# A change to a kernel

A Trainium2 kernel in raw Bass. Each change is traced through the code before it is run; then its result is given, and at the end why.

## The inputs

From the reference program:

~~~python
D_MODEL = 1024
BATCH = 1
SEQ = 256
DEPTH = 1
N_META = 16
EPS = 1e-6
MLA_HEADS = 8
Q_LORA = 384
KV_LORA = 256
QK_NOPE = 64
QK_ROPE = 32
V_DIM = 64
ROPE_BASE = 10000.0
Q_BLOCK = 128
LRU_WIDTH = D_MODEL
LRU_BLOCKS = 8
LRU_BW = LRU_WIDTH // LRU_BLOCKS
CONV_WIDTH = 4
LRU_C = 8.0
N_EXPERTS = 32
TOP_K = 4
D_FF = D_MODEL
SWIGLU_ALPHA = 1.702
SWIGLU_LIMIT = 7.0
EXPERT_BLOCK = 128
OFF_CQ = 0
OFF_CKV = OFF_CQ + Q_LORA
OFF_KR = OFF_CKV + KV_LORA
OFF_RX = OFF_KR + QK_ROPE
OFF_RG = OFF_RX + LRU_WIDTH
OFF_GATE = OFF_RG + LRU_WIDTH
D_IN = OFF_GATE + 2 * D_MODEL
kernel_name = 'hybrid_mla_rglru_moe_meta'
_drawn_inputs = setup_inputs
def setup_inputs(seed: int = 0) -> dict:
    key = jax.random.key(seed)
    ks = jax.random.split(key, 32)
    f32 = jnp.float32
    def nrm(k, shape, scale):
        return jax.random.normal(k, shape, f32) * scale
    def gain(k, shape):
        return 1.0 + 0.01 * jax.random.normal(k, shape, f32)
    L = DEPTH
    a0 = jax.random.uniform(ks[13], (L, LRU_WIDTH), f32, 0.9, 0.999)
    return {
        'x': nrm(ks[0], (BATCH, SEQ, D_MODEL), 1.0),
        'meta_tokens': nrm(ks[1], (N_META, D_MODEL), 1.0),
        'norm_mix_g': gain(ks[2], (L, D_MODEL)),
        'w_in': nrm(ks[3], (L, D_MODEL, D_IN), D_MODEL ** -0.5),
        'b_gate': nrm(ks[4], (L, 2 * D_MODEL), 0.02),
        'q_norm_g': gain(ks[5], (L, Q_LORA)),
        'w_uq': nrm(ks[6], (L, Q_LORA, MLA_HEADS * (QK_NOPE + QK_ROPE)), Q_LORA ** -0.5),
        'kv_norm_g': gain(ks[7], (L, KV_LORA)),
        'w_ukv': nrm(ks[8], (L, KV_LORA, MLA_HEADS * (QK_NOPE + V_DIM)), KV_LORA ** -0.5),
        'w_ao': nrm(ks[9], (L, MLA_HEADS * V_DIM, D_MODEL), (MLA_HEADS * V_DIM) ** -0.5),
        'conv_w': nrm(ks[10], (L, CONV_WIDTH, LRU_WIDTH), CONV_WIDTH ** -0.5),
        'conv_b': nrm(ks[11], (L, LRU_WIDTH), 0.02),
        'w_rg_a': nrm(ks[12], (L, LRU_BLOCKS, LRU_BW, LRU_BW), LRU_BW ** -0.5),
        'b_rg_a': nrm(ks[14], (L, LRU_WIDTH), 0.02),
        'w_rg_x': nrm(ks[15], (L, LRU_BLOCKS, LRU_BW, LRU_BW), LRU_BW ** -0.5),
        'b_rg_x': nrm(ks[16], (L, LRU_WIDTH), 0.02),
        'rg_lambda': jnp.log(a0) - jnp.log1p(-a0),
        'w_ro': nrm(ks[17], (L, LRU_WIDTH, D_MODEL), LRU_WIDTH ** -0.5),
        'w_out': nrm(ks[18], (L, D_MODEL, D_MODEL), D_MODEL ** -0.5),
        'norm_ffn_g': gain(ks[19], (L, D_MODEL)),
        'w_router': nrm(ks[20], (L, D_MODEL, N_EXPERTS), D_MODEL ** -0.5),
        'b_router': nrm(ks[21], (L, N_EXPERTS), 0.01),
        'w_up': nrm(ks[22], (L, N_EXPERTS, D_MODEL, 2 * D_FF), D_MODEL ** -0.5),
        'b_up': nrm(ks[23], (L, N_EXPERTS, 2 * D_FF), 0.02),
        'w_down': nrm(ks[24], (L, N_EXPERTS, D_FF, D_MODEL), D_FF ** -0.5),
        'b_down': nrm(ks[25], (L, N_EXPERTS, D_MODEL), 0.02),
        'norm_final_g': gain(ks[26], (D_MODEL,)),
    }
def setup_inputs(seed=0):
    import zlib
    import numpy as np
    out = dict(_drawn_inputs(seed))
    spreads = {}
    factors = {'b_gate': 3.245,
     'q_norm_g': 4.503,
     'kv_norm_g': 3.686,
     'b_rg_a': 33.802,
     'b_rg_x': 13.977,
     'b_up': 5.218,
     'b_down': 20.99,
     'norm_final_g': 176.431,
     'conv_b': 3.084,
     'norm_ffn_g': 3.097,
     'b_router': 4.33}
    for name, (base, spread) in spreads.items():
        noise = np.random.default_rng([zlib.crc32(name.encode()), seed]).standard_normal(out[name].shape)
        drawn = base * np.exp(spread * noise) if base else spread * noise
        out[name] = __import__('jax').numpy.asarray(drawn.astype(out[name].dtype))
    for name, factor in factors.items():
        out[name] = (out[name] * factor).astype(out[name].dtype)
    return out
~~~

## The kernel

This version passes the check below. Parts that the changes do not touch are left out, as marked.

~~~python
import math
from contextlib import ExitStack
import numpy as np
import concourse.bass as bass
from concourse import mybir
F32 = mybir.dt.float32
I32 = mybir.dt.int32
ALU = mybir.AluOpType
ACT = mybir.ActivationFunctionType
AX_X = mybir.AxisListType.X
P = 128
D = 1024
N_META = 16
SEQ = 256
T = SEQ + N_META
# ... lines 16 to 23 left out
E = 32
TOP_K = 4
F = 1024
# ... lines 27 to 31 left out
OFF_RG = OFF_RX + D
OFF_GATE = OFF_RG + D
KT = D // P
QT = Q_LORA // P
KVT = KV_LORA // P
TT = SEQ // P
# ... lines 38 to 42 left out
CAP = 64
BLOCKS = SEQ // CAP
UNROLL = 4
GROUPS = E // UNROLL
# ... lines 47 to 49 left out
NCOL = E * BLOCKS + UNROLL
VEC_ROWS = [("norm_mix_g", 8), ("q_norm_g", 3), ("kv_norm_g", 2), ("b_gate", 16), ("conv_w", 32),
# ... lines 52 to 58 left out
CA = {}
_n = 0
for _name, _w in (("ones", 128), ("ident", 128), ("mask", 272), ("rot", 32), ("cos", T), ("sin", T)):
# ... lines 62 to 64 left out
CB = {}
_n = 0
for _name, _w in (("upper", 128), ("slot_id", 128), ("pick", NCOL), ("block_base", NCOL)):
# ... lines 68 to 70 left out
def constants():
# ... lines 72 to 86 left out
    b[:, slice(*CB["upper"])] = np.triu(np.ones((P, P), np.float32), 1)
    b[:, slice(*CB["slot_id"])] = np.arange(P) % CAP
    n = np.arange(NCOL)
    b[:2 * E, slice(*CB["pick"])] = (n[None, :] % E == np.arange(2 * E)[:, None] % E)
    b[:, slice(*CB["block_base"])] = CAP * (n // E)
    return a, b
def mixer_loads():
# ... lines 94 to 97 left out
    for p in range(5):
        loads += [("in", OFF_GATE + D + 256 * p, 256)] if p < 4 else []
# ... lines 100 to 106 left out
def load_width(kind, w):
    return {"in": KT * w, "ro": KT * w, "uq": QT * w, "ukv": KVT * w, "ao": 4 * w, "out": 2 * D, "gates": 4 * P}[kind]
# ... lines 109 to 120 left out
def layer(nc, x_in, xT_in, vec_in, ca_in, cb_in, w_mix,
          norm_ffn_g, w_router, b_router, w_exp, b_up, b_down, norm_final_g, out):
    with ExitStack() as ctx:
        def sb(name, shape, dt=F32):
            return ctx.enter_context(nc.sbuf_tensor(name, shape, dt))
        def sem(name):
            return ctx.enter_context(nc.semaphore(name))
        ring = sb("ring", [P, SLOTS, SLOT])
        X = sb("X", [P, TT, D])
# ... lines 130 to 134 left out
        ps = ctx.enter_context(nc.psum_tensor("ps", [P, 8, 512], F32))
        at = [0]
        def view(n, start=None):
            a = at[0] if start is None else start
            if start is None:
                at[0] += n
            assert a + n <= WORK, (a, n)
            return work[:, a:a + n]
        xnT = view(KT * T).rearrange("p (k t) -> p k t", k=KT)
# ... lines 144 to 147 left out
        cq = view(QT * SEQ).rearrange("p (k t) -> p k t", k=QT)
        ckv_at = at[0]
        ckv = view(KVT * T).rearrange("p (k t) -> p k t", k=KVT)
        oT = view(4 * SEQ).rearrange("p (k t) -> p k t", k=4)
        rg_at = at[0]
        rxp = view(2 * (T + 3)).rearrange("p (k t) -> p k t", k=2)
        xc = view(2 * T).rearrange("p (k t) -> p k t", k=2)
        tr = view(2 * T).rearrange("p (k t) -> p k t", k=2)
        ti = view(2 * T).rearrange("p (k t) -> p k t", k=2)
        av = view(2 * T).rearrange("p (k t) -> p k t", k=2)
        th = view(2 * T).rearrange("p (k t) -> p k t", k=2)
        xg = view(2 * SEQ).rearrange("p (k t) -> p k t", k=2)
        ug = view(2 * SEQ).rearrange("p (k t) -> p k t", k=2)
        gel_at = at[0]
        gel = view(KT * SEQ).rearrange("p (k t) -> p k t", k=KT)
        PT = view(2 * 384, cq_at).rearrange("p (b k q) -> p b k q", b=2, k=3)
        S = view(2 * T, ckv_at).rearrange("p (b t) -> p b t", b=2)
        xT = view(KT * T, rg_at).rearrange("p (k t) -> p k t", k=KT)
        sqq = view(QT * SEQ, rg_at + 4 * D - 768).rearrange("p (k t) -> p k t", k=QT)
        sqk = view(KVT * T, cq_at + 1312).rearrange("p (k t) -> p k t", k=KVT)
        rq = view(SEQ, rg_at + 1100)
        rk = view(T, rg_at + 1100 + SEQ)
# ... lines 170 to 176 stand in the diff
        xn2 = view(TT * D).rearrange("p (i d) -> p i d", i=TT)
        gfin = view(D)
        posm = view(TT * NCOL).rearrange("p (i n) -> p i n", i=TT)
        gate = view(TT * NCOL).rearrange("p (i n) -> p i n", i=TT)
        lg = view(TT * E).rearrange("p (i e) -> p i e", i=TT)
        selm = view(TT * E).rearrange("p (i e) -> p i e", i=TT)
        tmp = view(6 * E).rearrange("p (k e) -> p k e", k=6)
        assert at[0] <= q_at + HEADS * SEQ
        at[0] = q_at + HEADS * SEQ
        gffn = view(D)
        wr = view(KT * E).rearrange("p (k e) -> p k e", k=KT)
        brt = view(E)
        cb = view(NCB)
        bup = view(F)
        xeT = view(2 * KT * P).rearrange("p (b k t) -> p b k t", b=2, k=KT)
        assert at[0] <= ckv_at + KVT * T
        at[0] = ckv_at + KVT * T
        sel = view(2 * CAP).rearrange("p (b t) -> p b t", b=2)
        pick = view(TT * P).rearrange("p (i u t) -> p i u t", i=TT, u=2)
        gpick = view(TT * P).rearrange("p (i t) -> p i t", i=TT)
        gpickT = view(2 * TT * P).rearrange("p (b i t) -> p b i t", b=2, i=TT)
        hg = view(512)
# ... lines 199 to 207 left out
        sqf = view(TT * D, hT_at).rearrange("p (i d) -> p i d", i=TT)
        flag_i = sb("flag_i", [1, 1], I32)
        ident = ca[:, slice(*CA["ident"])]
        ones = ca[:, slice(*CA["ones"])]
# ... lines 212 to 216 left out
        slot_id = cb[:, slice(*CB["slot_id"])]
        pick_e = cb[:, slice(*CB["pick"])]
        block_base = cb[:, slice(*CB["block_base"])]
        def v(name, i):
            c = VEC_AT[name] + i
            return vec[:, c:c + 1]
# ... lines 223 to 236 left out
        epsc = col(1)
        mx = col(2)
        nmx = col(2)
        sm = col(2)
        rsm = col(2)
        ss2 = col(2)
        rs2 = col(2)
        top8 = col(16)
        nm1 = col(2)
        ngt = col(2)
        esum = col(2)
        cmax = col(2)
        ssf = col(2)
        ssh = col(4)
        rsf = col(2)
        slot_loaded = [sem(f"slot_loaded{s}") for s in range(SLOTS)]
        weights_used = sem("weights_used")
        const_in, vec_in_s, x_in_s = (
            sem(n) for n in ("const_in", "vec_in_s", "x_in_s"))
        xT_in_s = [sem(f"xT_in{c}") for c in range(4)]
        moe_in, bdn_in, gfin_in = (
            sem(n) for n in ("moe_in", "bdn_in", "gfin_in"))
        dve_chain = sem("dve_chain")
        softplus_in, sp_exp, hc_ready, consts_set = (
# ... lines 261 to 266 stand in the diff
        lora_std, lora_ready, krot_done, qrot_done, rope_ready = (
            sem(n) for n in ("lora_std", "lora_ready", "krot_done", "qrot_done", "rope_ready"))
        scores_done, scores_read, rowmax_ready, exp_done, probs_ready = (
            sem(n) for n in ("scores_done", "scores_read", "rowmax_ready", "exp_done", "probs_ready"))
        probsT_done, probsT_ready, attn_done, attn_ready = (
            sem(n) for n in ("probsT_done", "probsT_ready", "attn_done", "attn_ready"))
        conv_ready, gelu_arg, gelu_tanh, gelu_free, lru_tanh = (
            sem(n) for n in ("conv_ready", "gelu_arg", "gelu_tanh", "gelu_free", "lru_tanh"))
        lru_arg, lru_sqrt, recurrence_done = (
            sem(n) for n in ("lru_arg", "lru_sqrt", "recurrence_done"))
        branch_done, branch_read, out_done, h_half, h_sumsq = (
            sem(n) for n in ("branch_done", "branch_read", "out_done", "h_half", "h_sumsq"))
        h_var, h_std, xn2_ready = (
            sem(n) for n in ("h_var", "h_std", "xn2_ready"))
        wr_ready, hT_done, hT_ready, hT_ready2, logits_done = (
            sem(n) for n in ("wr_ready", "hT_done", "hT_ready", "hT_ready2", "logits_done"))
        mask_ready, gexp_done, pos_done, pos_done_read, gate_ready = (
            sem(n) for n in ("mask_ready", "gexp_done", "pos_done", "pos_done_read", "gate_ready"))
        gateT_done, flag_ready, pick_ready, route_ready = (
            sem(n) for n in ("gateT_done", "flag_ready", "pick_ready", "route_ready"))
        y_zeroed, gather_done, xeT_ready = (
            sem(n) for n in ("y_zeroed", "gather_done", "xeT_ready"))
        gpickT_done, gpickT_ready, hidden_read, glu_ready, sig_done = (
            sem(n) for n in ("gpickT_done", "gpickT_ready", "hidden_read", "glu_ready", "sig_done"))
        lin_ready, act_ready, actT_done, actT_ready, y_ready = (
            sem(n) for n in ("lin_ready", "act_ready", "actT_done", "actT_ready", "y_ready"))
        scat_done, scat_added = (
            sem(n) for n in ("scat_done", "scat_added"))
        last_scat, last_added, f_sumsq, f_var, f_std = (
            sem(n) for n in ("last_scat", "last_added", "f_sumsq", "f_var", "f_std"))
        fin_ready, out_stored = (
            sem(n) for n in ("fin_ready", "out_stored"))
# ... lines 299 to 322 left out
        def _(spe):
            for c in (0, 2):
                spe.dma_start(xT[:, 2 * c:2 * c + 2, :], xT_in[:, 2 * c:2 * c + 2, :]).then_inc(xT_in_s[c], 16)
# ... lines 326 to 355 left out
        def _(pool):
            pool.wait_ge(attn_ready, NU)
            pool.dma_start(gffn, norm_ffn_g[0:1, :].broadcast_to([P, D])).then_inc(moe_in, 16)
            pool.dma_start(wr, w_router[0].rearrange("(k p) e -> p k e", p=P)).then_inc(moe_in, 16)
            pool.dma_start(brt, b_router[0:1, :].broadcast_to([P, E])).then_inc(moe_in, 16)
            pool.dma_start(cb, cb_in[:, :]).then_inc(moe_in, 16)
            for b in range(2):
                pool.dma_start(bup[E * b:E * b + E, :], b_up[0, :, F * b:F * b + F]).then_inc(moe_in, 16)
            pool.wait_ge(y_zeroed, 1)
            for c in range(2):
                pool.dma_start(y[CAP * c:CAP * c + E, :], b_down[0, :, 512 * c:512 * c + 512]).then_inc(bdn_in, 16)
            pool.wait_ge(h_half, 2 * TT)
            pool.dma_start(gfin, norm_final_g.rearrange("(a d) -> a d", a=1).broadcast_to([P, D])).then_inc(gfin_in, 16)
        @block.tensor
        def _(pe):
# ... lines 371 to 381 left out
                return ring[:, slot_of(n), :].rearrange("p (k n) -> p k n", k=k)
            load_at = {}
            for n, (kind, a, w) in enumerate(LOADS):
                load_at[(kind, a)] = n
            def begin(job):
                n = JOB[job]
                if n >= 3:
                    pe.wait_ge(proj_read, n - 2)
                return n % 3
            def in_cols(c):
                for (kind, a), n in load_at.items():
                    if kind == "in" and a <= c < a + LOADS[n][2]:
                        return n, c - a, LOADS[n][2]
            def project(job, c, width, lo, hi, part=0, last=False):
                n, o, w = in_cols(c)
                wait_load(n)
                b = begin(job)
                wv = ring[:, slot_of(n), 0:KT * w].rearrange("p (k n) -> p k n", k=KT)
                for k in range(KT):
                    ins = nc.tensor.matmul(ps[part:part + width, b, 0:hi - lo], wv[:, k, o:o + width],
                                           xnT[:, k, lo:hi], start=(k == 0), stop=(k == KT - 1))
                    if k == 0:
                        settle(ins)
# ... lines 405 to 416 stand in the diff
                pe.wait_ge(xn_ready, k + 1)
                for i in range(2):
                    ins = nc.tensor.matmul(ps[:, i, 0:SEQ], wv[:, k, P * i:P * i + P], xnT[:, k, N_META:T],
                                           start=(k == 0), stop=(k == KT - 1))
                    if k == KT - 1:
                        ins.then_inc(proj_done, 1)
            owed[0] += 1
            project(("cq", 2), OFF_CQ + 2 * P, P, N_META, T)
            for i in range(KVT):
                project(("ckv", i), OFF_CKV + P * i, P, 0, T, last=(i == 0))
            project(("kr", 0), OFF_KR, ROPE, 0, T, part=NOPE, last=True)
            project(("rx", 0), OFF_RX, P, 0, T)
            project(("rx", 1), OFF_RX + P, P, 0, T, last=True)
            pe.wait_ge(const_in, 16)
            pe.wait_ge(lora_sq, 2)
            for k in range(QT):
                ins = nc.tensor.matmul(ps[:, 4, 0:SEQ], ones, sqq[:, k, :], start=(k == 0), stop=(k == QT - 1))
            ins.then_inc(lora_sum, 1)
            for k in range(KVT):
                ins = nc.tensor.matmul(ps[:, 5, 0:T], ones, sqk[:, k, :], start=(k == 0), stop=(k == KVT - 1))
            ins.then_inc(lora_sum, 1)
            pe.wait_ge(proj_read, JOB[("kr", 0)] + 1)
            nc.tensor.matmul(ps[NOPE:QD, 6, 0:T], rotm, kh[NOPE:QD, 0, :], start=True, stop=True).then_inc(krot_done, 1)
# ... lines 440 to 562 left out
            for p in range(4):
                for i in (2 * p, 2 * p + 1):
                    project(("gr", i), OFF_GATE + D + P * i, P, N_META, T, last=(i % 2 == 1))
# ... lines 566 to 593 left out
            def router(i):
                pe.wait_ge(hT_ready, i + 1)
                for k in range(KT):
                    if k == 4:
                        pe.wait_ge(hT_ready2, i + 1)
                    ins = nc.tensor.matmul(ps[:, i, 0:E], hT[:, i, k, :], wr[:, k, :], start=(k == 0), stop=(k == KT - 1))
                ins.then_inc(logits_done, 1)
            pe.wait_ge(proj_read, len(jobs))
            pe.wait_ge(branch_read, 15)
            for i in range(TT):
                for r in range(4):
                    n = load_at[("out", 2 * r)]
                    if i == 0:
                        wait_load(n)
                        if r == 3:
                            pe.wait_ge(branch_read, 16)
                    wv = wslot(n, 2)
                    for k in range(2):
                        for c in range(2):
                            ins = nc.tensor.matmul(ps[:, 2 * i + c, :], mT[:, 2 * r + k, P * i:P * i + P],
                                                   wv[:, k, 512 * c:512 * c + 512],
                                                   start=(r == 0 and k == 0), stop=(r == 3 and k == 1))
                            if i == 0 and k == 0 and c == 0:
                                settle(ins)
                    if i == 1:
                        ins.then_inc(weights_used, 1)
                        if r == 2:
                            turn_h(0)
                if i == 0:
                    ins.then_inc(out_done, 1)
            pe.wait_ge(wr_ready, 1)
# ... lines 625 to 637 stand in the diff
                        ins = nc.tensor.matmul(ps[:, 2 + h, P * j:P * j + P], xn2[:, i, P * (4 * h + j):P * (4 * h + j) + P],
                                               pick[:, i, :, :], start=(i == 0), stop=(i == TT - 1))
                ins.then_inc(gather_done, 1)
            def turn_route(bank, o):
# ... lines 642 to 652 stand in the diff
                    ins = nc.tensor.matmul(ps[:, 6 + c, :], gpickT[CAP * c:CAP * c + CAP, (u + 1) % 2, i, :],
                                           y[CAP * c:CAP * c + CAP, :], start=True, stop=True)
                ins.then_inc(scat_done, 1)
            pe.wait_ge(xn2_ready, TT)
            pe.wait_ge(pick_ready, 1)
            gather(0)
            gather(1)
            pe.wait_ge(gate_ready, 1)
            for i in range(TT):
# ... lines 662 to 670 stand in the diff
                    n = it * UNROLL + u
                    w0 = u * PER_EXPERT
                    def loaded(m):
                        s = (M0 + m) % SLOTS
                        before = sum(16 for q in range(s, M0, SLOTS))
                        pe.wait_ge(slot_loaded[s], it * (16 * UNROLL * PER_EXPERT // SLOTS) + (before + 16 * (m // SLOTS + 1)))
                        return s
                    for k in range(KT):
                        if u % 2 == 0 and k % 4 == 0:
                            pe.wait_ge(xeT_ready, n + (k // 4 + 1))
                        if k % SPAN == 0:
                            s = loaded(w0 + k)
                        for q in range(4):
                            c, b = q % 2, q // 2
                            ins = nc.tensor.matmul(ps[CAP * c:CAP * c + CAP, b, :], xeT[:, u // 2, k, CAP * (u % 2):CAP * (u % 2) + CAP],
                                                   ring[:, s + k % SPAN, 512 * q:512 * q + 512], start=False, stop=(k == KT - 1))
                        if k % SPAN == SPAN - 1:
                            ins.then_inc(weights_used, SPAN)
                        if k == 1:
                            pe.wait_ge(y_ready, n + 1)
                            scatter(u, 0, it)
                    if u % 2 == 0:
# ... lines 693 to 695 left out
                    pe.wait_ge(route_ready, n + 2)
                    pe.wait_ge(hidden_read, n + 1)
                    up_bias((u + 1) % 2)
# ... lines 699 to 706 left out
                    for t in range(4):
# ... lines 708 to 710 left out
                        for k in range(2):
                            f = 2 * t + k
                            g, j = f // 4, f % 4
                            for c in range(2):
                                ins = nc.tensor.matmul(ps[CAP * c:CAP * c + CAP, 5, :], actT[:, j, CAP * g:CAP * g + CAP],
# ... lines 716 to 721 left out
                experts(it)
            with pe.If(over > 0):
                with pe.Fori(1, BLOCKS) as j:
                    with pe.Fori(0, GROUPS) as i:
                        experts(j * GROUPS + i)
                pe.wait_ge(y_ready, BLOCKS * E + 1)
                pe.wait_ge(scat_added, TT * BLOCKS * E + 1)
            pe.wait_ge(y_ready, E + 1)
            pe.wait_ge(scat_added, TT * E + 1)
            for i in range(TT):
                for c in range(2):
                    nc.tensor.matmul(ps[:, (6 if i == 0 else 4) + c, :], gpickT[CAP * c:CAP * c + CAP, 1, i, :],
                                     y[CAP * c:CAP * c + CAP, :], start=True, stop=True).then_inc(last_scat, 1)
        @block.scalar
        def _(act):
            for c in (1, 3):
                act.dma_start(xT[:, 2 * c:2 * c + 2, :], xT_in[:, 2 * c:2 * c + 2, :]).then_inc(xT_in_s[c], 16)
            act.dma_start(vec[:, :], vec_in[:, :]).then_inc(vec_in_s, 16)
            act.dma_start(ca[:, P:], ca_in[:, P:]).then_inc(const_in, 16)
            act.wait_ge(consts_set, 1)
            nc.scalar.activation(dummy, dummy, ACT.Sqrt)
            for c in (0, 2):
# ... lines 744 to 750 stand in the diff
                n = JOB[job]
                kind, i = job
                b = n % 3
                act.wait_ge(proj_done, n + 1)
                if kind == "cq":
                    ins = nc.scalar.activation(cq[:, i, :], ps[:, b, 0:SEQ], ACT.Copy)
                elif kind == "ckv":
                    ins = nc.scalar.activation(ckv[:, i, :], ps[:, b, 0:T], ACT.Copy)
                elif kind == "kr":
                    ins = nc.scalar.activation(kh[NOPE:QD, 0, :], ps[NOPE:QD, b, 0:T], ACT.Copy)
                elif kind == "rx":
                    if i == 0:
                        act.wait_ge(xs_read, 1)
                    if i >= 2:
                        act.wait_ge(conv_ready, i - 1)
                    ins = nc.scalar.activation(rxp[:, i % 2, CONV - 1:], ps[:, b, 0:T], ACT.Copy)
                elif kind == "q":
                    ins = nc.scalar.activation(qh[0:QD, i, :], ps[0:QD, b, 0:SEQ], ACT.Copy)
                elif kind == "k":
                    nc.scalar.activation(kh[0:NOPE, 2 * i, :], ps[0:NOPE, b, 0:T], ACT.Copy)
                    ins = nc.scalar.activation(kh[0:NOPE, 2 * i + 1, :], ps[NOPE:P, b, 0:T], ACT.Copy)
                elif kind == "v":
# ... lines 773 to 779 left out
                elif kind == "ra":
                    if i >= 2:
                        act.wait_ge(recurrence_done, i // 2)
                    ins = nc.scalar.activation(tr[:, i % 2, :], ps[:, b, 0:T], ACT.Tanh, bias=hba[:, i:i + 1], scale=0.5)
                elif kind == "ri":
                    ins = nc.scalar.activation(ti[:, i % 2, :], ps[:, b, 0:T], ACT.Tanh, bias=hbx[:, i:i + 1], scale=0.5)
                elif kind == "gr":
# ... lines 787 to 790 left out
                    ins = nc.scalar.activation(ta[:, i % 4, :], ps[:, b, 0:SEQ], ACT.Tanh, bias=hbg[:, 8 + i:9 + i], scale=0.5)
                else:
                    act.wait_ge(branch_read, 4 + i + 1)
                    ins = nc.scalar.activation(ta[:, i % 4, :], ps[:, b, 0:SEQ], ACT.Tanh, bias=hbg[:, i:i + 1], scale=0.5)
# ... lines 795 to 813 left out
            def attention_exp(s):
# ... lines 815 to 818 left out
                nc.scalar.activation(S[:, s % 2, 0:nk(b)], S[:, s % 2, 0:nk(b)], ACT.Exp, bias=nmx[:, s % 2:s % 2 + 1],
                                     accum_out=sm[:, s % 2:s % 2 + 1]).then_inc(exp_done, 1)
            def gelu(p):
                act.wait_ge(gelu_arg, p + 1)
                nc.scalar.activation(ug, ug, ACT.Tanh, scale=GELU_C).then_inc(gelu_tanh, 1)
            def decay(p):
# ... lines 825 to 827 left out
                for k in range(2):
                    i = 2 * p + k
                    nc.scalar.activation(av[:, k, :], tr[:, k, :], ACT.Exp, bias=hc[:, i:i + 1], scale=hc[:, i:i + 1])
                    nc.scalar.activation(th[:, k, :], tr[:, k, :], ACT.Tanh, bias=nhc[:, i:i + 1],
                                         scale=nhc[:, i:i + 1])
                    ins = nc.scalar.activation(tr[:, k, :], tr[:, k, :], ACT.Exp, bias=hc2[:, i:i + 1],
                                               scale=hc2[:, i:i + 1])
                ins.then_inc(lru_tanh, 1)
            def input_scale(p):
                act.wait_ge(lru_arg, p + 1)
                nc.scalar.activation(th, th, ACT.Sqrt, scale=0.25).then_inc(lru_sqrt, 1)
            for job in jobs:
                read(job)
                if job == ("rx", 1):
                    act.wait_ge(lora_var, 2)
                    nc.scalar.activation(rq, rq, ACT.Sqrt).then_inc(lora_std, 1)
                    nc.scalar.activation(rk, rk, ACT.Sqrt).then_inc(lora_std, 1)
# ... lines 845 to 855 left out
            for i in range(TT):
# ... lines 857 to 867 left out
                nc.scalar.activation(rs2[:, i:i + 1], ss2[:, i:i + 1], ACT.Sqrt).then_inc(h_std, 1)
            act.wait_ge(mask_ready, 1)
            for i in range(TT):
                nc.scalar.activation(lg[:, i, :], lg[:, i, :], ACT.Exp, bias=nm1[:, i:i + 1]).then_inc(gexp_done, 1)
# ... lines 872 to 881 left out
            def experts(it):
                for u in range(UNROLL):
# ... lines 884 to 886 left out
                    nc.scalar.activation(sg, hg, ACT.Sigmoid, scale=ALPHA).then_inc(sig_done, 1)
# ... lines 888 to 900 left out
                experts(it)
            act.wait_ge(flag_ready, 1)
            over = act.value_load(flag_i[0:1, 0:1], min_val=0, max_val=1)
            with act.If(over > 0):
                with act.Fori(1, BLOCKS) as j:
                    with act.Fori(0, GROUPS) as i:
                        experts(j * GROUPS + i)
            nc.scalar.activation(rs2[:, 0:1], rs2[:, 0:1], ACT.Sqrt)
            for i in range(TT):
                for c in range(2):
                    act.wait_ge(last_added, 2 * i + c + 1)
                    nc.scalar.activation(sqf[:, i, 512 * c:512 * c + 512], X[:, i, 512 * c:512 * c + 512], ACT.Square,
                                         accum_out=ssh[:, 2 * i + c:2 * i + c + 1]).then_inc(f_sumsq, 1)
                act.wait_ge(f_var, i + 1)
                nc.scalar.activation(rsf[:, i:i + 1], ssf[:, i:i + 1], ACT.Sqrt).then_inc(f_std, 1)
        @block.vector
        def _(dve):
            chain = [0]
            def link(ins):
                chain[0] += 1
                ins.then_inc(dve_chain, 1)
                dve.wait_ge(dve_chain, chain[0])
            V = nc.vector
# ... lines 924 to 929 stand in the diff
                 .then_inc(xsq_dve, 1)
            dve.wait_ge(vec_in_s, 16)
# ... lines 932 to 940 stand in the diff
            V.tensor_scalar(hbx, vec[:, VEC_AT["b_rg_x"]:VEC_AT["b_rg_x"] + 8], 0.5, None, ALU.mult)
            V.tensor_scalar(hbg, vec[:, VEC_AT["b_gate"]:VEC_AT["b_gate"] + 16], 0.5, None, ALU.mult)
            link(V.tensor_scalar(sp[:, 8:16], lam, -1.0, None, ALU.mult))
            V.tensor_tensor(sp[:, 0:8], sp[:, 8:16], lam, ALU.max).then_inc(softplus_in, 1)
            dve.wait_ge(sp_exp, 1)
            link(V.tensor_scalar(sp[:, 16:24], sp[:, 0:8], 2.0, None, ALU.add))
            link(V.reciprocal(sp[:, 16:24], sp[:, 16:24]))
            link(V.tensor_tensor(sp[:, 16:24], sp[:, 0:8], sp[:, 16:24], ALU.mult))
            link(V.tensor_tensor(sp[:, 0:8], sp[:, 16:24], sp[:, 16:24], ALU.mult))
            link(V.tensor_scalar(sp[:, 24:32], sp[:, 0:8], 1.0 / 17, 1.0 / 15, ALU.mult, ALU.add))
            for d in (13, 11, 9, 7, 5, 3, 1):
                link(V.tensor_tensor(sp[:, 24:32], sp[:, 24:32], sp[:, 0:8], ALU.mult))
                link(V.tensor_scalar(sp[:, 24:32], sp[:, 24:32], 1.0 / d, None, ALU.add))
            link(V.tensor_tensor(sp[:, 24:32], sp[:, 24:32], sp[:, 16:24], ALU.mult))
            link(V.tensor_scalar(sp[:, 8:16], sp[:, 8:16], 0.0, None, ALU.max))
            link(V.scalar_tensor_tensor(out=sp[:, 24:32], in0=sp[:, 24:32], scalar=2.0, in1=sp[:, 8:16],
                                        op0=ALU.mult, op1=ALU.add))
            V.tensor_scalar(hc, sp[:, 24:32], -LRU_C / 2, None, ALU.mult)
            V.tensor_scalar(hc2, sp[:, 24:32], -LRU_C, None, ALU.mult)
            V.tensor_scalar(nhc, sp[:, 24:32], LRU_C / 2, None, ALU.mult).then_inc(hc_ready, 1)
            dve.wait_ge(xn_ready, KT)
            V.memset(rxp[:, :, 0:CONV - 1], 0.0).then_inc(xs_read, 1)
# ... lines 963 to 985 left out
            link(V.reciprocal(rq, rq))
# ... lines 987 to 990 left out
            link(V.reciprocal(rk, rk))
# ... lines 992 to 1040 left out
            def softmax_in(s):
# ... lines 1042 to 1051 left out
                link(V.tensor_reduce(mx[:, k:k + 1], S[:, k, 0:w], AX_X, ALU.max))
                V.tensor_scalar(nmx[:, k:k + 1], mx[:, k:k + 1], -1.0, None, ALU.mult).then_inc(rowmax_ready, 1)
            def softmax_out(s):
# ... lines 1055 to 1057 left out
                link(V.reciprocal(rsm[:, k:k + 1], sm[:, k:k + 1]))
# ... lines 1059 to 1085 left out
                    if i % 2 == 1:
                        recur(i // 2 - 1)
                    conv(i)
                if kind == "rg" and i % 2 == 1:
                    gelu_arg_of(i // 2)
                if kind == "ri" and i % 2 == 1:
                    recur_arg(i // 2)
                if job == ("gr", 1):
                    recur(3)
                if kind == "gr" and i % 2 == 1 and i > 1:
                    merge_rec(i - 3)
                    merge_rec(i - 2)
            merge_rec(KT - 2)
            merge_rec(KT - 1)
            for i in range(KT):
                merge_attn(i)
            def pick_tokens(n):
                at_slot = slot_id.rearrange("p (i u t) -> p i u t", i=1, u=2).broadcast_to([P, TT, 2, CAP])
                wanted = posm[:, :, bass.ds(n, 2)].rearrange("p i (u t) -> p i u t", t=1).broadcast_to([P, TT, 2, CAP])
                V.tensor_tensor(pick, at_slot, wanted, ALU.is_equal).then_inc(pick_ready, 1)
            def route(n, par):
                for i in range(TT):
                    V.tensor_scalar(gpick[:, i, :], slot_id, posm[:, i, bass.ds(n, 1)], gate[:, i, bass.ds(n, 1)],
# ... lines 1109 to 1119 stand in the diff
                                       op0=ALU.mult, op1=ALU.mult).then_inc(xn2_ready, 1)
            dve.wait_ge(x_in_s, 16 * TT)
            for i in range(TT):
                if i == 0:
                    dve.wait_ge(out_done, 1)
                else:
                    dve.wait_ge(weights_used, M0)
                for c in range(2):
                    xi = X[:, i, 512 * c:512 * c + 512]
                    ins = V.scalar_tensor_tensor(out=xi, in0=ps[:, 2 * i + c, :], scalar=0.5, in1=xi,
                                                 op0=ALU.mult, op1=ALU.add)
                    ins.then_inc(h_half, 1)
                if i == 0:
                    V.memset(y, 0.0).then_inc(y_zeroed, 1)
# ... lines 1134 to 1139 stand in the diff
                dve.wait_ge(hT_done, 2 * i + 2)
                V.tensor_copy(hT[:, i, 4:8, :], ps[:, 5 + 2 * i, :].rearrange("p (k t) -> p k t", k=4))\
                 .then_inc(hT_ready2, 1)
                if i == 1:
                    logits(0)
                    dve.wait_ge(h_sumsq, i + 1)
                    V.tensor_scalar(ss2[:, i:i + 1], ss2[:, i:i + 1], 1.0 / D, EPS, ALU.mult, ALU.add).then_inc(h_var, 1)
                dve.wait_ge(h_std, i + 1)
                link(V.reciprocal(rs2[:, i:i + 1], rs2[:, i:i + 1]))
                if i == 0:
                    normed(0)
            ins = logits(1)
            link(ins)
            V.tensor_scalar(nm1.rearrange("p (i k) -> p i k", k=1), t8[:, :, 0:1], -1.0, None, ALU.mult)
            k4 = t8[:, :, TOP_K - 1:TOP_K].broadcast_to([P, TT, E])
            gt, eq, rank = (tmp[:, 2 * q:2 * q + 2, :] for q in range(3))
            V.tensor_tensor(eq, lg, k4, ALU.is_equal)
            link(V.tensor_tensor(gt, lg, k4, ALU.is_gt))
            link(V.tensor_reduce(ngt, gt, AX_X, ALU.add))
            for i in range(TT):
                ins = V.tensor_tensor_scan(rank[:, i, :], ones[:, 0:E], eq[:, i, :], ngt[:, i:i + 1], ALU.mult, ALU.add)
            link(ins)
            link(V.scalar_tensor_tensor(out=eq, in0=rank, scalar=TOP_K + 0.5, in1=eq, op0=ALU.is_lt, op1=ALU.mult))
            V.tensor_tensor(selm, gt, eq, ALU.add).then_inc(mask_ready, 1)
            normed(1)
            dve.wait_ge(mask_ready, 1)
            dve.wait_ge(pos_done, 1)
            link(V.scalar_tensor_tensor(out=rank, in0=ps[:, 2, 0:TT * E].rearrange("p (i e) -> p i e", i=TT), scalar=1.0,
                                        in1=selm, op0=ALU.add, op1=ALU.mult))
            for j in range(BLOCKS + 1):
                w = min(E, NCOL - E * j)
                bb = block_base[:, E * j:E * j + w].rearrange("p (a n) -> p a n", a=1).broadcast_to([P, TT, w])
                ins = V.scalar_tensor_tensor(out=posm[:, :, E * j:E * j + w], in0=rank[:, :, 0:w], scalar=-1.0,
                                             in1=bb, op0=ALU.add, op1=ALU.subtract)
                if j == 0:
                    link(ins)
                    pick_tokens(0)
            dve.wait_ge(gexp_done, TT)
            link(V.tensor_tensor(lg, lg, selm, ALU.mult))
            link(V.tensor_reduce(esum, lg, AX_X, ALU.add))
            link(V.reciprocal(esum, esum))
            for i in range(TT):
                for j in range(BLOCKS + 1):
                    w = min(E, NCOL - E * j)
# ... lines 1184 to 1192 stand in the diff
            dve.sem_inc(scat_added, 1)
            def add_scattered(n, i):
                dve.wait_ge(scat_done, n * TT + (i + 1))
                xi = X[:, i, :].rearrange("p (c n) -> p c n", c=2)
                V.tensor_tensor(xi, ps[:, 6:8, :], xi, ALU.add).then_inc(scat_added, 1)
            def experts(it):
                for u in range(UNROLL):
                    n = it * UNROLL + u
                    if u % 2 == 0:
                        dve.wait_ge(gather_done, n + 2)
                        pick_tokens(n + 2)
                    dve.wait_ge(gpickT_done, n + 1)
                    route(n + 1, (u + 1) % 2)
                    add_scattered(n, 0)
                    dve.wait_ge(weights_used, n * PER_EXPERT + (M0 + KT))
                    V.tensor_scalar(hg, ps[:, 0, :], LIMIT, None, ALU.min).then_inc(glu_ready, 1)
                    V.tensor_scalar(hl, ps[:, 1, :], LIMIT, -LIMIT, ALU.min, ALU.max).then_inc(hidden_read, 1)
                    dve.wait_ge(hidden_read, n + 1)
                    V.scalar_tensor_tensor(out=hl, in0=hl, scalar=1.0, in1=hg, op0=ALU.add, op1=ALU.mult)\
                     .then_inc(lin_ready, 1)
                    dve.wait_ge(lin_ready, n + 1)
                    dve.wait_ge(sig_done, n + 1)
                    V.tensor_tensor(act_h, hl, sg, ALU.mult).then_inc(act_ready, 1)
# ... lines 1216 to 1228 left out
            def final_var(i):
                dve.wait_ge(f_sumsq, 2 * i + 2)
                link(V.tensor_tensor(ssf[:, i:i + 1], ssh[:, 2 * i:2 * i + 1], ssh[:, 2 * i + 1:2 * i + 2], ALU.add))
                V.tensor_scalar(ssf[:, i:i + 1], ssf[:, i:i + 1], 1.0 / D, EPS, ALU.mult, ALU.add).then_inc(f_var, 1)
            def final_norm(i):
                dve.wait_ge(f_std, i + 1)
                link(V.reciprocal(rsf[:, i:i + 1], rsf[:, i:i + 1]))
# ... lines 1236 to 1246 left out
_INS = ["x", "xT", "vec", "ca", "cb", "w_mix",
        "norm_ffn_g", "w_router", "b_router", "w_exp", "b_up", "b_down", "norm_final_g"]
def kernel(**inputs):
# ... lines 1250 to 1254 left out
    arrays["xT"] = np.ascontiguousarray(h0.T.reshape(KT, P, T).transpose(1, 0, 2))
    arrays["w_mix"] = pack_mixer(arrays)
    arrays["ca"], arrays["cb"] = constants()
    up = arrays.pop("w_up")[0].reshape(E, KT // SPAN, SPAN, P, 2 * F).transpose(0, 1, 3, 2, 4)
    down = arrays.pop("w_down")[0].reshape(E, 4 // SPAN, 2 * SPAN, P, D).transpose(0, 1, 3, 2, 4)
    arrays["w_exp"] = np.concatenate([up.reshape(E, KT // SPAN, P, SPAN * SLOT), down.reshape(E, 4 // SPAN, P, SPAN * SLOT)],
# ... lines 1261 to 1267 left out
    args.append(nc.dram_tensor("out_0_dram", (1, SEQ, D), F32, kind="ExternalOutput").ap())
# ... lines 1269 to 1271 left out
~~~

## The check

Each version is built for the chip and then run in the instruction-level simulator with its race detector on. The run must end, and the outputs must be finite and agree with the reference within bounds. A version can fail by a data race, a semaphore race, a deadlock, NaN or inf, wrong values, a read of memory that it has not written, or a refusal by the build. The simulator fills memory that was never written with NaN and refuses most reads of bytes that still belong to an earlier tile. The race detector takes semaphore waits and drains, with what follows from them, as order. Queue order serves between TensorE's matmuls and transposes, except in the row-tile case below; on another engine it does not order a compute instruction's write after an earlier compute instruction's read, whatever the distance. It also counts as data races, when nothing orders them, two engines on one PSUM bank and 32-partition quadrant, reads included; two matmuls from different row tiles of one tiling mode into one bank and quadrant; and two Pool instructions in which different Q7 cores both read or both write the same 16 partitions, the cores being counted from each operand's start partition. A wait on an engine's compute instruction covers its earlier compute instructions. Most reads of SBUF or PSUM bytes last written under another tensor's name are refused, padding included.

## Change 1, to the kernel above

~~~diff
--- before.py
+++ after.py
@@ -170,7 +170,8 @@
         ropeu = view(2 * SEQ, gel_at + 6 * SEQ).rearrange("p (k t) -> p k t", k=2)
         q_at = KT * T
         xsq = view(KT * T, q_at).rearrange("p (k t) -> p k t", k=KT)
-        rx_std = view(T, rg_at + KT * T)
+        rx_std = view(T // 4, rg_at + KT * T)
+        spread = view(P, rg_at + KT * T + T)
         mT = view(KT * SEQ, rg_at).rearrange("p (k t) -> p k t", k=KT)
         ta = view(4 * SEQ, rg_at + 2 * (T + 3) + 10 * T).rearrange("p (k t) -> p k t", k=4)
         at[0] = 0
@@ -261,6 +262,8 @@
             sem(n) for n in ("softplus_in", "sp_exp", "hc_ready", "consts_set"))
         xsq_act, xsq_dve, xsum_done, xstd_done, xn_ready = (
             sem(n) for n in ("xsq_act", "xsq_dve", "xsum_done", "xstd_done", "xn_ready"))
+        rstd_ready, rstd_done, sel0_ready, logits_read = (
+            sem(n) for n in ("rstd_ready", "rstd_done", "sel0_ready", "logits_read"))
         xs_read = sem("xs_read")
         proj_done, proj_read, lora_sq, lora_sum, lora_var = (
             sem(n) for n in ("proj_done", "proj_read", "lora_sq", "lora_sum", "lora_var"))
@@ -405,12 +408,24 @@
                 ins.then_inc(proj_done, 1)
                 if last:
                     owed[0] += 1
+            def keep_clock(bank, n):
+                for _ in range(n):
+                    nc.tensor.matmul(ps[:, bank, 0:P], ones, ones, start=True, stop=True)
             pe.wait_ge(consts_set, 1)
+            keep_clock(0, 9)
+            Q = T // 4
             for k in range(KT):
                 if k % 2 == 0:
                     pe.wait_ge((xsq_act, xsq_dve)[k // 2 % 2], k // 4 + 1)
-                ins = nc.tensor.matmul(ps[:, 7, 0:T], ones, xsq[:, k, :], start=(k == 0), stop=(k == KT - 1))
+                for q in range(4):
+                    ins = nc.tensor.matmul(ps[32 * q:32 * q + 32, 7, 0:Q], ones[:, 0:32], xsq[:, k, Q * q:Q * q + Q],
+                                           start=(k == 0), stop=(k == KT - 1))
             ins.then_inc(xsum_done, 1)
+            pe.wait_ge(rstd_ready, 1)
+            for q in range(4):
+                ins = nc.tensor.matmul(ps[:, 3 + q, 0:Q], spread[32 * q:32 * q + 32, :], rx_std[32 * q:32 * q + 32, :],
+                                       start=True, stop=True)
+            ins.then_inc(rstd_done, 1)
             wait_load(load_at[("in", 0)])
             wv = wslot(load_at[("in", 0)], KT)
             for k in range(KT):
@@ -625,13 +640,22 @@
             router(0)
             turn_h(1)
             router(1)
+            def up_bias(par):
+                for q in range(4):
+                    c, b = q % 2, q // 2
+                    nc.tensor.matmul(ps[CAP * c:CAP * c + CAP, b, :], sel[E * b:E * b + E, par, :],
+                                     bup[E * b:E * b + E, 512 * c:512 * c + 512], start=True, stop=False)
+            pe.wait_ge(sel0_ready, 1)
+            pe.wait_ge(logits_read, 1)
+            up_bias(0)
+            keep_clock(7, 4)
             pe.wait_ge(mask_ready, 1)
             nc.tensor.matmul(ps[:, 2, 0:E], upper, selm[:, 0, :], start=True, stop=True)
             nc.tensor.matmul(ps[:, 2, E:2 * E], ones, selm[:, 0, :], start=True, stop=False, skip_group_check=True)
             nc.tensor.matmul(ps[:, 2, E:2 * E], upper, selm[:, 1, :], start=False, stop=True, skip_group_check=True)\
               .then_inc(pos_done, 1)
-            nc.tensor.matmul(ps[:, 1, 64:64 + E], ones, selm[:, 0, :], start=True, stop=False)
-            nc.tensor.matmul(ps[:, 1, 64:64 + E], ones, selm[:, 1, :], start=False, stop=True).then_inc(pos_done, 1)
+            nc.tensor.matmul(ps[:, 5, 0:E], ones, selm[:, 0, :], start=True, stop=False)
+            nc.tensor.matmul(ps[:, 5, 0:E], ones, selm[:, 1, :], start=False, stop=True).then_inc(pos_done, 1)
             def gather(h):
                 for j in range(4):
                     for i in range(TT):
@@ -642,11 +666,6 @@
                 for i in range(TT):
                     ins = nc.tensor.transpose(ps[:, bank, o + P * i:o + P * i + P], gpick[:, i, :], ident)
                 ins.then_inc(gpickT_done, 1)
-            def up_bias(par):
-                for q in range(4):
-                    c, b = q % 2, q // 2
-                    nc.tensor.matmul(ps[CAP * c:CAP * c + CAP, b, :], sel[E * b:E * b + E, par, :],
-                                     bup[E * b:E * b + E, 512 * c:512 * c + 512], start=True, stop=False)
             def scatter(u, i, it):
                 pe.wait_ge(scat_added, (it * UNROLL + u) * TT + (i + 1))
                 for c in range(2):
@@ -662,9 +681,8 @@
                 ins = nc.tensor.transpose(ps[:, 4, P * i:P * i + P], gate[:, i, 0:P], ident)
             ins.then_inc(gateT_done, 1)
             pe.wait_ge(route_ready, 1)
+            pe.wait_ge(pos_done_read, 1)
             turn_route(5, 0)
-            pe.wait_ge(pos_done_read, 1)
-            up_bias(0)
             pe.wait_ge(bdn_in, 32)
             def experts(it):
                 for u in range(UNROLL):
@@ -744,7 +762,7 @@
                 act.wait_ge(xT_in_s[c], 16)
                 nc.scalar.activation(xsq[:, 2 * c:2 * c + 2, :], xT[:, 2 * c:2 * c + 2, :], ACT.Square).then_inc(xsq_act, 1)
             act.wait_ge(xsum_done, 1)
-            nc.scalar.activation(rx_std, ps[:, 7, 0:T], ACT.Sqrt, bias=epsc, scale=1.0 / D).then_inc(xstd_done, 1)
+            nc.scalar.activation(rx_std, ps[:, 7, 0:T // 4], ACT.Sqrt, bias=epsc, scale=1.0 / D).then_inc(xstd_done, 1)
             act.wait_ge(softplus_in, 1)
             nc.scalar.activation(sp[:, 0:8], sp[:, 0:8], ACT.Exp, scale=-1.0).then_inc(sp_exp, 1)
             def read(job):
@@ -924,6 +942,9 @@
             V.memset(dummy, 1.0)
             V.memset(epsc, EPS)
             V.memset(ones, 1.0).then_inc(consts_set, 1)
+            link(V.memset(spread, 0.0))
+            for q in range(4):
+                ins = V.memset(spread[32 * q:32 * q + 1, :], 1.0)
             for c in (1, 3):
                 dve.wait_ge(xT_in_s[c], 16)
                 V.tensor_tensor(xsq[:, 2 * c:2 * c + 2, :], xT[:, 2 * c:2 * c + 2, :], xT[:, 2 * c:2 * c + 2, :], ALU.mult)\
@@ -932,9 +953,12 @@
             dve.wait_ge(xstd_done, 1)
             for c in (0, 2):
                 dve.wait_ge(xT_in_s[c], 16)
-            link(V.reciprocal(rx_std, rx_std))
+            V.reciprocal(rx_std, rx_std).then_inc(rstd_ready, 1)
+            dve.wait_ge(rstd_done, 1)
             for k in range(KT):
-                V.scalar_tensor_tensor(out=xnT[:, k, :], in0=xT[:, k, :], scalar=v("norm_mix_g", k), in1=rx_std,
+                V.scalar_tensor_tensor(out=xnT[:, k, :].rearrange("p (q t) -> p q t", q=4),
+                                       in0=xT[:, k, :].rearrange("p (q t) -> p q t", q=4),
+                                       scalar=v("norm_mix_g", k), in1=ps[:, 3:7, 0:T // 4],
                                        op0=ALU.mult, op1=ALU.mult).then_inc(xn_ready, 1)
             lam = vec[:, VEC_AT["rg_lambda"]:VEC_AT["rg_lambda"] + 8]
             V.tensor_scalar(hba, vec[:, VEC_AT["b_rg_a"]:VEC_AT["b_rg_a"] + 8], 0.5, None, ALU.mult)
@@ -1109,11 +1133,18 @@
                                     ALU.is_equal, ALU.mult)
                 V.tensor_scalar(sel[0:2 * E, par, :], ones[0:2 * E, 0:CAP], pick_e[0:2 * E, bass.ds(n, 1)], None, ALU.mult)\
                  .then_inc(route_ready, 1)
+            def route_first():
+                for i in range(TT):
+                    ins = V.tensor_scalar(gpick[:, i, :], slot_id, posm[:, i, 0:1], gate[:, i, 0:1],
+                                          ALU.is_equal, ALU.mult)
+                ins.then_inc(route_ready, 1)
             t8 = top8.rearrange("p (i k) -> p i k", i=TT)
             def logits(i):
                 dve.wait_ge(logits_done, i + 1)
                 link(V.scalar_tensor_tensor(out=lg[:, i, :], in0=ps[:, i, 0:E], scalar=rs2[:, i:i + 1], in1=brt,
                                             op0=ALU.mult, op1=ALU.add))
+                if i == 1:
+                    dve.sem_inc(logits_read, 1)
                 return V.max(t8[:, i, :], lg[:, i, :])
             def normed(i):
                 V.scalar_tensor_tensor(out=xn2[:, i, :], in0=X[:, i, :], scalar=rs2[:, i:i + 1], in1=gffn,
@@ -1134,6 +1165,8 @@
                     dve.wait_ge(moe_in, 16 * 6)
                     g8 = vec[:, VEC_AT["norm_ffn_g"]:VEC_AT["norm_ffn_g"] + KT].rearrange("p (k a) -> p k a", a=1)
                     V.tensor_tensor(wr, wr, g8.broadcast_to([P, KT, E]), ALU.mult).then_inc(wr_ready, 1)
+                    V.tensor_scalar(sel[0:2 * E, 0, :], ones[0:2 * E, 0:CAP], pick_e[0:2 * E, 0:1], None, ALU.mult)\
+                     .then_inc(sel0_ready, 1)
                 if i == 0:
                     dve.wait_ge(h_sumsq, i + 1)
                     V.tensor_scalar(ss2[:, i:i + 1], ss2[:, i:i + 1], 1.0 / D, EPS, ALU.mult, ALU.add).then_inc(h_var, 1)
@@ -1184,9 +1217,9 @@
                     ins = V.tensor_scalar(gate[:, i, E * j:E * j + w], lg[:, i, 0:w], esum[:, i:i + 1], None, ALU.mult)
             ins.then_inc(gate_ready, 1)
             dve.wait_ge(gate_ready, 1)
-            route(0, 0)
+            route_first()
             dve.wait_ge(pos_done, 2)
-            V.tensor_reduce(cmax[:, 0:1], ps[:, 1, 64:64 + E], AX_X, ALU.max).then_inc(pos_done_read, 1)
+            V.tensor_reduce(cmax[:, 0:1], ps[:, 5, 0:E], AX_X, ALU.max).then_inc(pos_done_read, 1)
             dve.wait_ge(pos_done_read, 1)
             link(V.tensor_scalar(cmax[:, 1:2], cmax[:, 0:1], CAP + 0.5, None, ALU.is_gt))
             V.tensor_copy(flag_i[0:1, 0:1], cmax[0:1, 1:2]).then_inc(flag_ready, 1)
~~~

### Trace

1. Hunks in order.
- H1: `rx_std` shrinks to [128, 68] (T = 272, T // 4 = 68). New `spread` is [128, 128] at `rg_at + KT*T + T`.
- H2: new semaphores `rstd_ready`, `rstd_done`, `sel0_ready`, `logits_read`.
- H3 (PE): `keep_clock(0, 9)` into bank 0. The sum of squares is split over four quadrants of bank 7. Four new matmuls with `spread` and `rx_std` write banks 3 to 6.
- H4 (PE): `up_bias(0)` moves ahead of `mask_ready`, into banks 0 and 1. `keep_clock(7, 4)` is added. The count matmuls move from bank 1 to bank 5.
- H5, H6 (PE): the old `up_bias` definition and call go. The `pos_done_read` wait moves before `turn_route(5, 0)`.
- H7 (ACT): the Sqrt reads `ps[:, 7, 0:68]`.
- H8 (DVE): five memsets on `spread`.
- H9 (DVE): the reciprocal signals `rstd_ready`. The normalisation reads `ps[:, 3:7, 0:68]`.
- H10 to H12 (DVE): `route_first`, the `logits_read` increment, the early write of `sel[:, 0, :]`, and `cmax` from bank 5.

2. Placement of `spread`. KT*T = 2176, so `rx_std` is rg_at+2176..2244 and `spread` is rg_at+2448..2576. `xT` ends at rg_at+2176, with no overlap. Later tenants include `av` (rg_at+2182..2726: 550 + 3×544 = 2182); `rq`, `rk` (rg_at+1100..1628) are clear. All are views of one tensor `work`, so no foreign name is read. `av` is written in `decay`, behind `proj_done` waits that follow the `spread` matmuls on PE, which settles the reuse.

3. Order of the `spread` writes. `link(V.memset(spread, 0.0))` waits before the four single-partition memsets at partitions 0, 32, 64 and 96, which are disjoint. PE reads after `pe.wait_ge(rstd_ready, 1)`, raised by the later DVE reciprocal, and a wait on an engine's compute instruction covers its earlier compute instructions. Every byte is written before the read.

4. Sum of squares. For k = 0, q = 0..3, the output is `ps[32q:32q+32, 7, 0:68]` with `start=True`. The Trainium skill, "PSUM — Partial Sum Buffer", states that a first matmul clears bits only on the quadrants it writes, and that groups in different quadrants of one bank are independent. So q = 1 does not clear q = 0, and k = 1..7 accumulate. All operands start at SBUF partition 0, one row tile. Quadrant q holds tokens 68q..68q+67, with q = 3 ending at 272. ACT reads all 128 partitions after `xsum_done`, which sits on the last matmul.

5. Broadcast matmuls. For each q, `spread[32q:32q+32, :]` has ones only in row 32q, so the output on all 128 partitions is `rx_std[32q, 0:68]`, the reciprocal for token quarter q. These are four row tiles (0, 32, 64, 96). Do two share a bank? They write banks 3, 4, 5 and 6, one each, so no. DVE reads `ps[:, 3:7, 0:68]` as [128, 4, 68], matching `"p (q t) -> p q t", q=4`, after `rstd_done`. It has one PSUM tensor input, which is legal. The dropped `link` on the reciprocal is replaced by the chain `rstd_ready`, PE, `rstd_done`.

6. Reuse of banks 3 to 6 while DVE reads them. The cq matmuls use banks 0 and 1 and wait `xn_ready >= k + 1` up to 8, which covers all eight DVE reads. The `lora_sum` matmuls (banks 4, 5) and `krot` (bank 6) follow that wait, so they are ordered. `keep_clock(0, 9)` runs after `consts_set`, reads `ones`, and is followed in bank 0 by a matmul with `start=(k == 0)`, both full-array. Nothing else reads bank 0 that early.

7. Moved `up_bias(0)`. It writes bank 0 (q = 0, 1) and bank 1 (q = 2, 3), which `router(0)` and `router(1)` fill and `logits` reads. `dve.sem_inc(logits_read, 1)` follows `link(...)`, whose wait on `dve_chain` passes only when the read of bank 1 is complete, and that covers the earlier read of bank 0. `sel[:, 0, :]` comes through `sel0_ready`, written after `dve.wait_ge(moe_in, 16 * 6)`, which also covers `cb` and `bup`. Is there a cycle? The PE work that `logits(1)` needs ends with `router(1)`, which precedes the PE wait, so there is none. Row tiles: q = 0, 1 use partitions 0..31 into bank 0, q = 2, 3 use partitions 32..63 into bank 1, different banks. The condition that guards the `sel0_ready` line is left out; `wr_ready` shares that block.

8. Do the bias bits survive until the `start=False` expert matmuls? Between them, PE writes banks 7, 2, 5, 2/3 (gather), 4 and 5. None is bank 0 or 1, since the count matmuls moved off bank 1. The seed stays intact.

9. `keep_clock(7, 4)` writes `ps[:, 7, 0:128]` on all quadrants. Who reads bank 7? DVE copies `ps[:, 5 + 2 * i, :]`, which is bank 7 for i = 1, and signals `hT_ready2`. `router(1)` waits `hT_ready2 >= 2` at k = 4, before `keep_clock`. The ACT copy behind `hT_ready` is left out, but `router(1)` waits `hT_ready >= 2` as well, so whichever bank it reads is released. The next use of bank 7 is `scatter` with `start=True`, in row tiles 0 and 64 into banks 6 and 7. It follows the gathers, `gate_ready` and the `y_ready` wait. The c = 1 matmul uses another tiling mode than the full-array `keep_clock`, and the check's rule names row tiles of one mode.

10. Count matmuls in bank 5. The earlier reader is the DVE copy for i = 0 (bank 5), released by `hT_ready2 >= 1` in `router(0)`. `pos_done` goes to 1 on bank 2 and to 2 on bank 5, both from PE in order. DVE reads bank 2 after value 1 while PE writes bank 5, different banks. `cmax` reads bank 5 after `pos_done >= 2`. The `gate` transposes go to bank 4. `turn_route(5, 0)` overwrites bank 5 only after `pe.wait_ge(pos_done_read, 1)`, which H6 places before it. DVE raises `pos_done_read` after `route_first` without waiting on `gpickT_done`, so the wait is satisfiable.

11. `route_first`. It increments `route_ready` once, as `route(0, 0)` did, so `n + 2` stays matched: `route(n + 1, ...)` gives 2 at n = 0. The increment now sits on the last `gpick` write, covering both. `posm` and `gate` reads follow `dve.wait_ge(gate_ready, 1)`. `sel` parity 0 is rewritten by `route(2, 0)` at n = 1, after `gpickT_done >= 2`, a PE instruction later than `up_bias(0)`. The early `sel` write at ckv_at+544 lands on `oT` bytes (the view after `ckv`), last read by the mixer projections; it follows the DVE wait on `out_done`, a later PE matmul.

12. Weighing. No step reached a fault. The riskiest new accesses are the four row-tile matmuls, separated by `3 + q`, the early `up_bias(0)`, closed by `pe.wait_ge(logits_read, 1)` behind the `link`, and bank 5, closed by `pe.wait_ge(pos_done_read, 1)`. On the printed lines, the version is expected to pass.

Verdict before the run: it passes the check (chance of passing: 77 in 100).

### Result

The version passed the check. It also gave the right result on a Trainium2 chip.

## Why change 1 passed

A near version failed with a data race:

~~~text
PsumBankConflict: PSUM bank conflict (core 0): PE WRITE(ps) and the earlier PE WRITE(ps) both use PSUM bank 6, partitions 0-31, and nothing orders them: the earlier instruction is PE instruction #42 and engine PE is only synchronized with PE instructions through #41. PSUM collision: two Tensor Engine matmuls from different row tiles (stationary operands at SBUF partitions 0 and 32, tiling mode 32x128) write the same PSUM bank quadrant (partitions 0-127 and 0-127) without ordering. The PE array runs different row tiles of one tiling mode concurrently; on trn2 this is NRT error 1004 (PSUM_COLLISION) at 4 or more fp32 columns per matmul and silently wrong sums at 1-2 columns.
[cut]
~~~

From that version to this one:

~~~diff
--- before.py
+++ after.py
@@ -413,5 +413,5 @@
                     nc.tensor.matmul(ps[:, bank, 0:P], ones, ones, start=True, stop=True)
             pe.wait_ge(consts_set, 1)
-            keep_clock(6, 9)
+            keep_clock(0, 9)
             Q = T // 4
             for k in range(KT):
@@ -424,5 +424,5 @@
             pe.wait_ge(rstd_ready, 1)
             for q in range(4):
-                ins = nc.tensor.matmul(ps[:, 6, Q * q:Q * q + Q], spread[32 * q:32 * q + 32, :], rx_std[32 * q:32 * q + 32, :],
+                ins = nc.tensor.matmul(ps[:, 3 + q, 0:Q], spread[32 * q:32 * q + 32, :], rx_std[32 * q:32 * q + 32, :],
                                        start=True, stop=True)
             ins.then_inc(rstd_done, 1)
@@ -957,5 +957,7 @@
             dve.wait_ge(rstd_done, 1)
             for k in range(KT):
-                V.scalar_tensor_tensor(out=xnT[:, k, :], in0=xT[:, k, :], scalar=v("norm_mix_g", k), in1=ps[:, 6, 0:T],
+                V.scalar_tensor_tensor(out=xnT[:, k, :].rearrange("p (q t) -> p q t", q=4),
+                                       in0=xT[:, k, :].rearrange("p (q t) -> p q t", q=4),
+                                       scalar=v("norm_mix_g", k), in1=ps[:, 3:7, 0:T // 4],
                                        op0=ALU.mult, op1=ALU.mult).then_inc(xn_ready, 1)
             lam = vec[:, VEC_AT["rg_lambda"]:VEC_AT["rg_lambda"] + 8]
~~~

The most fragile place is the four broadcast matmuls. Their operands `spread[32 * q:32 * q + 32, :]` and `rx_std[32 * q:32 * q + 32, :]` start at SBUF partitions 0, 32, 64 and 96, so they are four row tiles, and each writes all 128 PSUM partitions. The Trainium skill, "PSUM — Partial Sum Buffer", states the deciding rule: different row tiles cannot use one bank at the same time and software must keep them apart. The message agrees, and the check gives queue order no force across row tiles of one tiling mode in one bank and quadrant.

The near version wrote `ps[:, 6, Q * q:Q * q + Q]`: disjoint runs of 68 columns, all in bank 6, with no wait between them. The message names bank 6 and stationary operands at partitions 0 and 32, which are q = 0 and q = 1. At 68 columns each matmul is above the 4 at which the message and the skill report error 1004.

This version writes `ps[:, 3 + q, 0:Q]`, banks 3, 4, 5 and 6, one per row tile, and the vector engine reads `ps[:, 3:7, 0:T // 4]` to match. Later writes to banks 4 to 6 follow `pe.wait_ge(xn_ready, k + 1)` up to 8. The move of `keep_clock` to bank 0 alone: not run.

The trace in hindsight. Step 5 decided it: four row tiles into banks 3, 4, 5 and 6, the line whose absence failed the near version. One sentence of step 7 is false: the guard of the `sel0_ready` line is not left out. It is the printed `if i == 0:` above `V.memset(y, 0.0).then_inc(y_zeroed, 1)`, and the diff's lines from `dve.wait_ge(moe_in, 16 * 6)` continue that block at the same indentation; the verdict does not change. Step 2's list of later tenants omits `ti`, which ends at rg_at+2182 and covers the first 6 columns of `rx_std`. Step 8 rested on the left-out lines before the tensor engine's call `experts(it)`, and step 9 on the left-out ScalarE copy behind `hT_ready`; the pass settles these for the check. Step 11 took the mixer projections as the last readers of `oT` from left-out lines, and step 2 took one tensor `work` from `return work[:, a:a + n]` with the allocation left out.

To carry over. When a change adds matmuls of one tiling mode whose operands start at different SBUF partitions (0, 32, 64, 96) and whose outputs cover the same PSUM quadrants, check that each has its own bank, or that a wait or an explicit drain stands between them; disjoint columns of one bank do not separate them.
